# A change to a kernel

A Trainium2 kernel in raw Bass. Each change is traced through the code before it is run; then its result is given, and at the end why.

## The inputs

From the reference program:

~~~python
D_MODEL = 1024
BATCH = 1
SEQ = 2048
DEPTH = 1
D_MIX = D_MODEL
A_HEADS = 4
A_HEAD_DIM = 128
A_WIDTH = A_HEADS * A_HEAD_DIM
CONV_K = 4
CHUNK = 64
B_Q_HEADS = 8
B_KV_HEADS = 2
B_HEAD_DIM = 64
B_GROUP = B_Q_HEADS // B_KV_HEADS
B_WIDTH = B_Q_HEADS * B_HEAD_DIM
B_KV_WIDTH = B_KV_HEADS * B_HEAD_DIM
WINDOW = 128
BLOCK = 128
IN_SIZES = (A_WIDTH, A_WIDTH, A_WIDTH, A_WIDTH, A_HEADS, A_HEADS,
            B_WIDTH, B_KV_WIDTH, B_KV_WIDTH, B_WIDTH)
IN_COLS = sum(IN_SIZES)
DEEPNORM_ALPHA = (2 * DEPTH) ** 0.25
DEEPNORM_BETA = (8 * DEPTH) ** -0.25
LN_EPS = 1e-5
RMS_EPS = 1e-6
L2_EPS = 1e-6
kernel_name = "hybrid_deltanet_swa_sink_alibi_deepnorm"
_drawn_inputs = setup_inputs
def setup_inputs(seed: int = 0) -> dict:
    key = jax.random.key(seed)
    ks = jax.random.split(key, 10)
    x = jax.random.normal(ks[0], (BATCH, SEQ, D_MODEL), jnp.float32)
    col_scale = np.concatenate([
        np.ones(2 * A_WIDTH), np.full(A_WIDTH, DEEPNORM_BETA), np.ones(A_WIDTH + 2 * A_HEADS),
        np.ones(B_WIDTH + B_KV_WIDTH), np.full(B_KV_WIDTH, DEEPNORM_BETA), np.ones(B_WIDTH)]).astype(np.float32)
    w_in = jax.random.normal(ks[1], (DEPTH, D_MODEL, IN_COLS), jnp.float32) * (D_MODEL ** -0.5) * jnp.asarray(col_scale)
    conv_w = jax.random.normal(ks[2], (DEPTH, CONV_K, 3 * A_WIDTH), jnp.float32) * (CONV_K ** -0.5)
    a_log = jnp.log(jax.random.uniform(ks[3], (DEPTH, A_HEADS), jnp.float32, 1.0, 16.0))
    dt = jnp.exp(jax.random.uniform(ks[4], (DEPTH, A_HEADS), jnp.float32, math.log(1e-3), math.log(1e-1)))
    dt_bias = dt + jnp.log(-jnp.expm1(-dt))
    norm_w = 1.0 + 0.02 * jax.random.normal(ks[5], (DEPTH, A_HEAD_DIM), jnp.float32)
    sinks = 0.5 * jax.random.normal(ks[6], (DEPTH, B_Q_HEADS), jnp.float32)
    w_out = jax.random.normal(ks[7], (DEPTH, D_MIX, D_MODEL), jnp.float32) * (D_MIX ** -0.5) * DEEPNORM_BETA
    ln_g = 1.0 + 0.02 * jax.random.normal(ks[8], (DEPTH, D_MODEL), jnp.float32)
    ln_b = 0.02 * jax.random.normal(ks[9], (DEPTH, D_MODEL), jnp.float32)
    return {"x": x, "w_in": w_in, "conv_w": conv_w, "a_log": a_log, "dt_bias": dt_bias,
            "norm_w": norm_w, "sinks": sinks, "w_out": w_out, "ln_g": ln_g, "ln_b": ln_b}
def setup_inputs(seed=0):
    import zlib
    import numpy as np
    out = dict(_drawn_inputs(seed))
    spreads = {}
    factors = {'norm_w': 23.83, 'sinks': 36.698, 'ln_g': 8.98, 'ln_b': 8.558}
    for name, (base, spread) in spreads.items():
        noise = np.random.default_rng([zlib.crc32(name.encode()), seed]).standard_normal(out[name].shape)
        drawn = base * np.exp(spread * noise) if base else spread * noise
        out[name] = __import__('jax').numpy.asarray(drawn.astype(out[name].dtype))
    for name, factor in factors.items():
        out[name] = (out[name] * factor).astype(out[name].dtype)
    return out
~~~

## The kernel

This version passes the check below. Parts that the changes do not touch are left out, as marked.

~~~python
import math
from contextlib import ExitStack
import numpy as np
import concourse.bass as bass
from concourse import mybir
F32 = mybir.dt.float32
F32R = mybir.dt.float32r
U8 = mybir.dt.uint8
ALU = mybir.AluOpType
ACT = mybir.ActivationFunctionType
P = 128
T = 2048
D = 1024
KT = D // P
AH = 4
CONV = 4
UNIT = 512
SBS = T // UNIT
CH = UNIT // P
NT = T // P
LEVELS = 6
PAIRS = 4
BD = 64
ALPHA = 2.0 ** 0.25
LN_EPS, RMS_EPS, L2_EPS = 1e-5, 1e-6, 1e-6
MASKED = -(2.0 ** 100)
EXP_LN_SET = "natural_log_exp_and_others"
N_CONST = 10
LOWEST = -3.0e38
COPY_AT = {4: [[0], [], [1], [2, 3]], 2: [[], [], [0], [1]], 0: [[]] * 4}
SPLIT_PARTS = ((0, 0), (0, 1), (1, 0))
LEVEL_FILL = [[(0, 2), (1, 2)], [(1, 4)], [(1, 4)], [(1, 5)], [(1, 5)], [(1, 4)],
              [(2, 4)], [(2, 4)], [(2, 4)], [(2, 4)], [(2, 4)], []]
RAW_COPY_AT = (0, 2, 5)
START_FILL = (6, 8, 5, 3)
STEP_FILL = [([(2, 4)], [(3, 3)], [(3, 1)])] + [([(3, 2)], [(3, 3)], [(3, 1)])] * (CH - 1)
END_FILL = 2
CONV_AT = [[], [(0, 0), (0, 1)], [(0, 2), (0, 3)], [(1, 0), (1, 1)], [(1, 2), (1, 3)], []]
V_CONV_AT = [(0, 1), (1, 2), (1, 2), (1, 0)]
class Counter:
    def __init__(self, sem, per, start=0):
        self.sem, self.per, self.start = sem, per, start
    def at(self, slot, k):
        h, sb = slot
        return h * (SBS * self.per) + (self.start + sb * self.per + k)
def n_keys(j, s, i):
    return P if s == 0 and i == 0 else 2 * P
def next_slot(slot):
    h, sb = slot
    return (h, sb + 1) if sb < SBS - 1 else (h + 1, 0)
def build_layer(nc, xT, x, w_in, w_ba, conv_w, a_log, dt_bias, norm_w, sinks, w_out, ln_g, ln_b,
                c_tri, c_ident, c_masks, c_dist, c_slope, y_spill, g_rows, out):
    ctx = ExitStack()
    with ctx:
        def sb(name, shape, dt=F32):
            return ctx.enter_context(nc.sbuf_tensor(name, shape, dt))
        def sem(name):
            return ctx.enter_context(nc.semaphore(name))
        def counter(name, per):
            return Counter(sem(name), per)
        from_one = []
        def sem_from_one(name):
            from_one.append(sem(name))
            return from_one[-1]
        def counter_from_one(name, per):
            return Counter(sem_from_one(name), per, start=1)
        bank = [ctx.enter_context(nc.psum_tensor(f"bank{i}", [P, 512], F32)) for i in range(8)]
        dense_bank = bank[0:2]
        half_bank = bank[2:4]
        turn_bank = bank[4:6]
        xr = sb("xr", [P, 2, KT, T], F32R)
        w = sb("w", [P, 4, 2, KT, P], F32R)
        w_raw = sb("w_raw", [P, 2, KT * P])
        ident = sb("ident", [P, P])
        tri = sb("tri", [P, P])
        eps = sb("eps", [P, 2])
        closed = sb("closed", [P, P])
        masks = sb("masks", [P, 1 + LEVELS, P], U8)
        first, levels = masks[:, 0], masks[:, 1:]
        ones = sb("ones", [P, P])
        convw_all = sb("convw_all", [P, AH + 1, 3, CONV])
        convw = sb("convw", [P, 3, CONV])
        normw = sb("normw", [P, 1])
        dtb = sb("dtb", [P, AH])
        alog = sb("alog", [P, AH])
        ba_raw = sb("ba_raw", [P, KT, 2 * AH])
        ba_w = sb("ba_w", [P, 2, KT, 2 * AH], F32R)
        G_, EG, BETA, NBETA, EKD, EGT = range(6)
        cols_all = sb("cols_all", [P, AH, 6, NT])
        cols = sb("cols", [P, 6, NT])
        sums_sq = sb("sums_sq", [P, 2, CH])
        conv_in = sb("conv_in", [P, 3, CONV - 1 + UNIT])
        kq = sb("kq", [P, 2, 2, UNIT])
        v_ch = sb("v_ch", [P, UNIT])
        z_raw = sb("z_raw", [P, UNIT])
        gate = sb("gate", [P, UNIT])
        np_buf = sb("np_buf", [P, 2, CH, P])
        n_buf, p_buf = np_buf[:, 0], np_buf[:, 1]
        work = sb("work", [P, 8, CH, P])
        decay, pt, y_inv, t_inv, k_dec, beta_v, o_tok, o_scaled = (work[:, i] for i in range(8))
        x_stage = [work[:, 2 * i:2 * i + 2].rearrange("p a t n -> p a (t n)") for i in range(4)]
        state = sb("state", [P, P])
        resid = sb("resid", [P, P])
        v_new = sb("v_new", [P, P])
        q_state = sb("q_state", [P, P])
        y_out = sb("y_out", [P, 2, UNIT])
        masks_raw = y_out[:].rearrange("p a n -> p (a n)")[:, 0:(1 + LEVELS) * P]
        pre = gate[:, 0:7 * AH * NT].rearrange("p (a h t) -> p a h t", a=7, h=AH)
        ba_ch = work[0:2 * AH, 4:8].rearrange("p a t n -> p (a t n)")
        g_turned = work[0:AH * NT, 7, 0]
        ea = sb("ea", [P, AH])
        ln_ss = sb("ln_ss", [P, 2, CH])
        r_k = sb("r_k", [P, CH])
        rq2 = sb("rq2", [P, CH])
        col_s = sb("col_s", [P, CH])
        nb_rk = sb("nb_rk", [P, CH])
        w_ks = sb("w_ks", [P, CH])
        kd_s = sb("kd_s", [P, CH])
        ss_o = sb("ss_o", [P, CH])
        rms_in = sb("rms_in", [P, CH])
        rms_ln = sb("rms_ln", [P, CH])
        rms_sum = sb("rms_sum", [P, CH])
        o_scale = sb("o_scale", [P, CH])
        k_ch = work[:, 0:4].rearrange("p a t n -> p (a t n)")
        v_tok = work[:, 4:8].rearrange("p a t n -> p (a t) n")
        q_in = [kq[:, i, 0] for i in range(2)]
        z_in = [kq[:, i, 1] for i in range(2)]
        score = conv_in[:].rearrange("p a n -> p (a n)")[:, 0:4 * 256].rearrange("p (r h n) -> p r h n", r=2, h=2)
        p_turned = [np_buf[:, i] for i in range(2)]
        bias = z_raw[:].rearrange("p (h n) -> p h n", h=2)
        dist = cols_all[:].rearrange("p h c t -> p (h c t)")[:, 0:2 * P]
        SLOPE, SINK, NSINK = range(3)
        pair_all = sb("pair_all", [P, PAIRS, 3, 2])
        pair = sb("pair", [P, 3, 2])
        row_max = sb("row_max", [P, CH, 2])
        neg_max = sb("neg_max", [P, CH, 2])
        row_sum = sb("row_sum", [P, CH, 2])
        sink_in = sb("sink_in", [P, CH, 2])
        sink_exp = sb("sink_exp", [P, CH, 2])
        denom = sb("denom", [P, CH, 2])
        denom_inv = sb("denom_inv", [P, CH, 2])
        wo_rows = [xr[:, :, 2 * (k % 4):2 * (k % 4) + 2, (k // 4) * UNIT:(k // 4 + 1) * UNIT] for k in range(KT)]
        y_split = [xr[:, :, :, D + i * P:D + (i + 1) * P] for i in range(2)]
# ... lines 144 to 175 left out
        prep_ready = counter("prep_ready", 2)
# ... lines 177 to 202 left out
        g_turn_done = sem("g_turn_done")
        g_turned_ready = sem("g_turned_ready")
        g_stored = sem("g_stored")
        g_row_in = counter("g_row_in", 16)
# ... lines 207 to 263 left out
        def halves(buf):
            return [buf[:, 0:2], buf[:, 2:4]]
        def tiles(b, n=CH):
            return b[:, 0:n * P].rearrange("p (t n) -> p t n", n=P)
        def per_tile(col, n=CH):
            return col.unsqueeze(2).to_broadcast([P, n, P])
        def settle(engine):
            engine.sem_inc(passed[engine], 1)
        def dense(c, sbn, steps, place=None):
            place = c if place is None else place
            for s in steps:
                k, part = divmod(s, 3)
                wp, xp = SPLIT_PARTS[part]
                ins = nc.tensor.matmul(dense_bank[c % 2][:], w[:, place, wp, k, :],
                                       xr[:, xp, k, sbn * UNIT:(sbn + 1) * UNIT],
                                       start=(s == 0), stop=(s == 3 * KT - 1))
            return ins
        def count_b(unit, c):
            j, s = unit
            if type(j) is int and j == 0:
                return 64 + 4 * s + c + 1
            return j * 8 + (72 + 2 * s + c + 1)
        def next_tiles(j, s):
            nxt = next_slot((j, s))
            if type(j) is int and j == 0 and s < SBS - 1:
                return nxt, [(0, "k"), (1, "v"), (2, "q"), (3, "z")]
            if type(j) is int and j == PAIRS - 1 and s == SBS - 1:
                return nxt, []
            return nxt, [(0, "q"), (1, "z")]
        def attention_units(engine, program):
            for s in range(SBS):
                program(0, s)
            with engine.Fori(1, PAIRS - 1) as j:
                for s in range(SBS):
                    program(j, s)
            for s in range(SBS):
                program(PAIRS - 1, s)
        block = ctx.enter_context(nc.Block())
        @block.sync
        def _(sp):
            for one in from_one:
                sp.sem_inc(one, 1)
            def load_x(n):
                sbn, k2 = divmod(n, 4)
                if n >= 4:
                    sp.wait_ge(x_split, n - 3)
                sp.dma_start(x_stage[n % 4],
                             xT[2 * k2 * P:(2 * k2 + 2) * P, sbn * UNIT:(sbn + 1) * UNIT]
                             .rearrange("(k p) t -> p k t", p=P)).then_inc(x_in[n % 4], 16)
            def load_w(c, tile):
                sp.dma_start(w_raw[:, c % 2], tile).then_inc(w_landed[c % 2], 16)
# ... lines 315 to 323 left out
            for n in range(4, 16):
                load_x(n)
            sp.wait_ge(g_turned_ready, 1)
            sp.dma_start(g_rows[0:AH * NT], g_turned).then_inc(g_stored, 16)
            sp.dma_start(g_rows[AH * NT:(AH + 1) * NT], g_turned[0:NT]).then_inc(g_stored, 16)
            with sp.Fori(0, AH) as h:
                def load_next_w(c):
                    sp.wait_ge(w_ready, h * 4 + (4 + c - 1))
                    settle(sp)
                    load_w(c, w_in[bass.ds(h * 4 + (4 + c), 1)].rearrange("a p n -> (a p) n"))
                def store_y(s):
                    sp.wait_ge(y_out_ready.sem, y_out_ready.at((h, s), 1))
                    settle(sp)
                    sp.dma_start(y_spill[bass.ds(h, 1), :, s * UNIT:(s + 1) * UNIT].rearrange("a p n -> (a p) n"),
                                 y_out[:, s % 2]).then_inc(y_spilled[s % 2], 16)
# ... lines 339 to 348 left out
            def attention_unit(j, s):
                if s == 0 and not (type(j) is int and j == PAIRS - 1):
                    for c in range(2):
                        sp.wait_ge(w_ready, j * 2 + (19 + c))
                        settle(sp)
                        load_w(c, w_in[bass.ds(j * 2 + (20 + c), 1)].rearrange("a p n -> (a p) n"))
                if type(j) is int and j == PAIRS - 1:
                    for k in ((0, 1), (2, 3, 4, 5), (6, 7), ())[s]:
                        load_wo(k)
# ... lines 358 to 366 left out
            def load_wo(k):
                if k < 2:
                    sp.wait_ge(w_ready, 25 + k)
                else:
                    sp.wait_ge(wo_split, k - 1)
                sp.dma_start(w_raw[:, k % 2], w_out[k]).then_inc(w_landed[k % 2], 16)
            y_tiles = y_spill.rearrange("c p (t n) -> t p c n", n=P)
            def load_y_tile(t, i):
                sp.dma_start(y_tile[i], y_tiles[bass.ds(t, 1)].rearrange("a p c n -> (a p) c n")).then_inc(y_in[i], 16)
            def load_x_tile(t, i):
                sp.dma_start(x_tile[i], x[bass.ds(t * P, P)]).then_inc(xt_in[i], 16)
# ... lines 378 to 384 left out
            def store_tile(t2, i):
                t = t2 * 2 + i
                sp.wait_ge(shifted, t + 1)
                settle(sp)
                sp.dma_start(out[bass.ds(t * P, P)], res[i]).then_inc(out_sent[i], 16)
            with sp.Fori(0, NT // 2 - 1) as t2:
                for i in range(2):
                    sp.wait_ge(y_low, t2 * 2 + (i + 1))
                    settle(sp)
                    load_y_tile(t2 * 2 + (2 + i), i)
                for i in range(2):
                    sp.wait_ge(res_ready, t2 * 4 + (2 * i + 2))
                    settle(sp)
                    load_x_tile(t2 * 2 + (2 + i), i)
                for i in range(2):
                    store_tile(t2, i)
            for i in range(2):
                store_tile(NT // 2 - 1, i)
            for i in range(2):
                sp.wait_ge(out_sent[i], 16 * NT // 2 + 1)
        @block.gpsimd
        def _(pool):
            def split(c, landed, count):
                hi = w[:, c, 0].rearrange("p k n -> p (k n)")
                lo = w[:, c, 1].rearrange("p k n -> p (k n)")
                pool.wait_ge(w_landed[c % 2], landed)
                settle(pool)
                nc.gpsimd.tensor_scalar(hi, w_raw[:, c % 2], 1.0, None, ALU.mult).then_inc(w_high, 1)
                pool.wait_ge(w_high, count)
                nc.gpsimd.tensor_tensor(lo, w_raw[:, c % 2], hi, ALU.subtract).then_inc(w_ready, 1)
            for n in range(4):
                split(n, 16 * (n // 2 + 1), n + 1)
            pool.wait_ge(const_in, 16 * N_CONST)
            pool.wait_ge(x_split, 16)
            with pool.Fori(0, AH) as h:
                def clear_t(s):
                    pool.wait_ge(y_ready.sem, y_ready.at((h, s), 0))
                    settle(pool)
                    nc.gpsimd.tensor_copy(t_inv, ident[:].unsqueeze(1).to_broadcast([P, CH, P]))\
                        .then_inc(t_cleared.sem, 1)
                def split_next(c):
                    pool.wait_ge(dense_done.sem, dense_done.at((h, 3), c + 1))
                    split(c, h * 32 + 16 * (2 + c // 2 + 1), h * 4 + (4 + c + 1))
                clear_t(0)
                clear_t(1)
                clear_t(2)
                split_next(0)
                split_next(1)
                split_next(2)
                clear_t(3)
                split_next(3)
            for c in range(2):
                pool.wait_ge(dense_done.sem, count_b((0, SBS - 1), c))
                split(c, 16 * 11, 21 + c)
            with pool.Fori(1, PAIRS - 1) as j:
                for c in range(2):
                    pool.wait_ge(dense_done.sem, count_b((j, SBS - 1), c))
                    split(c, j * 16 + 16 * 11, j * 2 + (21 + c))
            for k in range(KT):
                pool.wait_ge(w_landed[k % 2], 16 * (14 + k // 2))
                pool.wait_ge(dense_done.sem, count_b((PAIRS - 1, k // 4), 1))
                raw = w_raw[:, k % 2].rearrange("p (a n) -> p a n", a=2)
                nc.gpsimd.tensor_scalar(wo_rows[k][:, 0], raw, 1.0, None, ALU.mult).then_inc(wo_high, 1)
                pool.wait_ge(wo_high, k + 1)
                nc.gpsimd.tensor_tensor(wo_rows[k][:, 1], raw, wo_rows[k][:, 0], ALU.subtract).then_inc(wo_split, 1)
            pool.wait_ge(gb_in, 32)
            with pool.Fori(0, NT // 2) as t2:
                for i in range(2):
                    pool.wait_ge(normed, t2 * 2 + (i + 1))
                    nc.gpsimd.tensor_tensor(res[i], res[i], gain, ALU.mult).then_inc(scaled, 1)
                    pool.wait_ge(scaled, t2 * 2 + (i + 1))
                    nc.gpsimd.tensor_tensor(res[i], res[i], shift, ALU.add).then_inc(shifted, 1)
        @block.tensor
        def _(pe):
            def project_first(c):
                pe.wait_ge(w_ready, c + 1)
                if c >= 2:
                    pe.wait_ge(raw_copied.sem, c - 1)
                for k2 in range(4):
                    pe.wait_ge(x_split, k2 + 1)
                    ins = dense(c, 0, range(6 * k2, 6 * k2 + 6))
                ins.then_inc(dense_done.sem, 1)
            project_first(0)
            project_first(1)
            pe.wait_ge(const_ready, 4)
            for sbn in range(SBS):
                pe.wait_ge(x_split, 4 * (sbn + 1))
                for n in range(24):
                    k, part = divmod(n, 3)
                    wp, xp = SPLIT_PARTS[part]
                    last = nc.tensor.matmul(bank[2 + sbn][0:2 * AH], ba_w[:, wp, k, :],
                                            xr[:, xp, k, sbn * UNIT:(sbn + 1) * UNIT], start=(n == 0), stop=(n == 23))
                last.then_inc(ba_projected, 1)
            project_first(2)
            for i in range(NT):
                pe.wait_ge(ba_copied, i // CH + 1)
                last = nc.tensor.transpose(bank[6][:, i * 8:(i + 1) * 8], ba_ch[:, i * P:(i + 1) * P],
                                           ident[0:2 * AH, 0:2 * AH])
            last.then_inc(ba_done, 1)
            project_first(3)
            pe.wait_ge(g_ready, 1)
            g_cols = pre[:, 5].rearrange("p h t -> p (h t)")
            nc.tensor.matmul(bank[3][:, 0:AH * NT], tri[:], g_cols, start=True, stop=True).then_inc(g_sums, 1)
            nc.tensor.matmul(bank[4][:, 0:AH * NT], ones[:], g_cols, start=True, stop=True).then_inc(g_sums, 1)
            pe.wait_ge(g_copied, 1)
            nc.tensor.transpose(bank[5][0:AH * NT, 0:P], pre[:, 2].rearrange("p h t -> p (h t)"), ident[:])\
                .then_inc(g_turn_done, 1)
            def turn_o(unit):
                pe.wait_ge(o_scaled_ready.sem, o_scaled_ready.at(unit, 1))
                for i in range(CH):
                    ins = nc.tensor.transpose(bank[6][:, i * P:(i + 1) * P], o_scaled[:, i], ident[:])
                ins.then_inc(ot_done.sem, 1)
            def slot_program(h, s):
                me = (h, s)
                nxt = next_slot(me)
                sbn = (s + 1) % SBS
                par = s % 2
                done = [0, 0, 0, 0]
                def fill(c, n):
                    a = done[c]
                    if a == 0:
                        if sbn == 0:
                            pe.wait_ge(w_ready, h * 4 + (4 + c + 1))
                        if c >= 2:
                            pe.wait_ge(raw_copied.sem, raw_copied.at(nxt, c - 1))
                        else:
                            pe.wait_ge(raw_copied.sem, raw_copied.at(me, c + 3))
                    ins = dense(c, sbn, range(a, a + n))
                    done[c] = a + n
                    if done[c] == 24:
                        ins.then_inc(dense_done.sem, 1)
                pe.wait_ge(prep_ready.sem, prep_ready.at(me, 1))
                if s > 0:
                    pe.wait_ge(o_ready.sem, o_ready.at(me, 0))
                    pe.wait_ge(state_ready.sem, state_ready.at(me, 0))
                for i in range(CH):
                    ins = nc.tensor.transpose(bank[5][:, i * P:(i + 1) * P], kq[:, par, 0, i * P:(i + 1) * P], ident[:])
                ins.then_inc(ktok_done.sem, 1)
                for i in range(CH):
                    ins = nc.tensor.transpose(bank[7][:, i * P:(i + 1) * P], kq[:, par, 1, i * P:(i + 1) * P], ident[:])
                ins.then_inc(qtok_done.sem, 1)
                for hf in range(2):
                    for i in range(2):
                        t = 2 * hf + i
                        ins = nc.tensor.matmul(half_bank[hf][:, i * 256:(i + 1) * 256],
                                               kq[:, par, 0, t * P:(t + 1) * P], kq[:, par, :, t * P:(t + 1) * P],
                                               start=True, stop=True)
                    ins.then_inc(kk_done.sem, 1)
                    if hf == 0 and s > 0:
                        turn_o((h, s - 1))
                fill(0, START_FILL[0])
                pe.wait_ge(prep_ready.sem, prep_ready.at(me, 2))
                pe.wait_ge(y_out_ready.sem, y_out_ready.at(me, 0))
                for i in range(CH):
                    ins = nc.tensor.transpose(bank[6][:, i * P:(i + 1) * P], v_ch[:, i * P:(i + 1) * P], ident[:])
                ins.then_inc(vtok_done.sem, 1)
                fill(0, START_FILL[1])
                for hf in range(2):
                    pe.wait_ge(zp_ready.sem, zp_ready.at(me, 2 * hf + 2))
                    for i in range(2):
                        ins = nc.tensor.transpose(half_bank[hf][:, i * P:(i + 1) * P], p_buf[:, 2 * hf + i], ident[:])
                    ins.then_inc(zt_done.sem, 1)
                fill(0, START_FILL[2])
                for hf in range(2):
                    pe.wait_ge(t1_ready.sem, t1_ready.at(me, hf + 1))
                    for i in range(2):
                        ins = nc.tensor.transpose(half_bank[hf][:, i * P:(i + 1) * P], t_inv[:, 2 * hf + i], ident[:])
                    ins.then_inc(y1_done.sem, 1)
                fill(0, START_FILL[3])
                for l in range(LEVELS):
                    for hf in range(2):
                        if l == 0:
                            pe.wait_ge(y1_copied.sem, y1_copied.at(me, hf + 1))
                        else:
                            pe.wait_ge(y_ready.sem, y_ready.at(me, 2 * (l - 1) + hf + 1))
                        for i in range(2):
                            t = 2 * hf + i
                            ins = nc.tensor.matmul(half_bank[hf][:, i * P:(i + 1) * P], n_buf[:, t], y_inv[:, t],
                                                   start=True, stop=True)
                        ins.then_inc(p_done.sem, 1)
                        if l > 0:
                            if l == 1:
                                pe.wait_ge(k_dec_ready.sem, k_dec_ready.at(me, 1))
                            for i in range(2):
                                ins = nc.tensor.transpose(turn_bank[hf][:, i * P:(i + 1) * P],
                                                          y_inv[:, 2 * hf + i], ident[:])
                            ins.then_inc(turn_done.sem, 1)
                    for c, n in LEVEL_FILL[2 * l]:
                        fill(c, n)
                    for hf in range(2):
                        pe.wait_ge(p_copied.sem, p_copied.at(me, 2 * l + hf + 1))
                        if l > 0:
                            pe.wait_ge(t_copied.sem, t_copied.at(me, 2 * (l - 1) + hf + 1))
                        for i in range(2):
                            t = 2 * hf + i
                            ins = nc.tensor.matmul(half_bank[hf][:, i * P:(i + 1) * P], t_inv[:, t], p_buf[:, t],
                                                   start=True, stop=True)
                        ins.then_inc(yy_done.sem, 1)
                    for c, n in LEVEL_FILL[2 * l + 1]:
                        fill(c, n)
                for i in range(CH):
                    if i == 0:
                        pe.wait_ge(beta_v_ready.sem, beta_v_ready.at(me, 1))
                        if s == 0:
                            pe.wait_ge(state_zeroed, h + 1)
                    pe.wait_ge(state_ready.sem, state_ready.at(me, i))
                    nc.tensor.matmul(bank[5][:, 0:P], kq[:, par, 0, i * P:(i + 1) * P], state[:],
                                     start=True, stop=True).then_inc(ks_done.sem, 1)
                    nc.tensor.matmul(bank[6][:, 0:P], kq[:, par, 1, i * P:(i + 1) * P], state[:],
                                     start=True, stop=True).then_inc(qs_done.sem, 1)
                    for c, n in STEP_FILL[i][0]:
                        fill(c, n)
                    if i == 0:
                        pe.wait_ge(y_ready.sem, y_ready.at(me, 2 * LEVELS))
                    pe.wait_ge(resid_ready.sem, resid_ready.at(me, i + 1))
                    nc.tensor.matmul(bank[5][:, 0:P], y_inv[:, i], resid[:], start=True, stop=True)\
                        .then_inc(tr_done.sem, 1)
                    for c, n in STEP_FILL[i][1]:
                        fill(c, n)
                    pe.wait_ge(v_new_ready.sem, v_new_ready.at(me, i + 1))
                    nc.tensor.matmul(bank[5][:, 0:P], k_dec[:, i], v_new[:], start=True, stop=True)\
                        .then_inc(kv_done.sem, 1)
                    nc.tensor.matmul(bank[7][:, 0:P], pt[:, i], v_new[:], start=True, stop=True)\
                        .then_inc(o_done.sem, 1)
                    for c, n in STEP_FILL[i][2]:
                        fill(c, n)
                fill(3, END_FILL)
                assert done == [24] * 4, done
                if s == SBS - 1:
                    turn_o(me)
            with pe.Fori(0, AH) as h:
                for s in range(SBS):
                    slot_program(h, s)
            def attention_unit(j, s):
                me = (j, s)
                nxt, kinds = next_tiles(j, s)
                todo = 24 * len(kinds)
                sbn = (s + 1) % SBS
                done = [0]
                def fill(n):
                    for _ in range(min(n, todo - done[0])):
                        c, step = divmod(done[0], 24)
                        if step == 0:
                            if sbn == 0:
                                pe.wait_ge(w_ready, j * 2 + (21 + c))
                            pe.wait_ge(raw_copied.sem, count_b(nxt, c) - 2)
                        ins = dense(c, sbn, [step], place=kinds[c][0])
                        done[0] += 1
                        if step == 23:
                            ins.then_inc(dense_done.sem, 1)
                first = type(j) is int and j == 0 and s == 0
                def scores(i):
                    qt = s * CH + i
                    k0 = max(qt - 1, 0) * P
                    n = (qt + 1) * P - k0
                    for hd in range(2):
                        rows = slice(hd * BD, (hd + 1) * BD)
                        if i >= 2:
                            pe.wait_ge(max_ready.sem, max_ready.at(me, 2 * (i - 2) + hd + 1))
                        nc.tensor.matmul(bank[2 + 2 * (i % 2) + hd][:, 0:n], q_in[s % 2][rows, i * P:(i + 1) * P],
                                         k_ch[rows, k0:k0 + n], start=True, stop=True).then_inc(score_done.sem, 1)
                def turn(i):
                    pe.wait_ge(p_scaled.sem, p_scaled.at(me, 2 * i + 2))
                    if i > 0:
                        pe.wait_ge(p_turned_ready.sem, p_turned_ready.at(me, i))
                    for hd in range(2):
                        for kb in range(1 if (s, i) == (0, 0) else 2):
                            q = 2 * hd + kb
                            ins = nc.tensor.transpose(bank[6][:, q * P:(q + 1) * P],
                                                      score[:, i % 2, hd, kb * P:(kb + 1) * P], ident[:])
                    ins.then_inc(p_turn_done.sem, 1)
                def values(i):
                    qt = s * CH + i
                    kbs = [0] if qt == 0 else [0, 1]
                    pe.wait_ge(p_turned_ready.sem, p_turned_ready.at(me, i + 1))
                    for hd in range(2):
                        for kb in kbs:
                            ins = nc.tensor.matmul(bank[7][hd * BD:(hd + 1) * BD, i * P:(i + 1) * P],
                                                   v_tok[:, max(qt - 1, 0) + kb, hd * BD:(hd + 1) * BD],
                                                   p_turned[i % 2][:, 2 * hd + kb],
                                                   start=(kb == kbs[0]), stop=(kb == kbs[-1]))
                    ins.then_inc(pv_done.sem, 1)
                if type(j) is int and j == 0 and s == 0:
                    pe.wait_ge(moved, 4)
                else:
                    pe.wait_ge(raw_copied.sem, count_b(me, 2 if (type(j) is int and j == 0) else 0))
                if not first:
                    pe.wait_ge(max_ready.sem, max_ready.at(me, 0))
                    pe.wait_ge(p_turned_ready.sem, p_turned_ready.at(me, 0))
                if type(j) is int and j == 0:
                    for i in range(CH):
                        ins = nc.tensor.transpose(bank[6][:, i * P:(i + 1) * P], v_ch[:, i * P:(i + 1) * P], ident[:])
                    ins.then_inc(vt_done.sem, 1)
                scores(0)
                scores(1)
                f = todo // 24 * 3
                fill(2 * f)
                if type(j) is int and j == 0:
                    pe.wait_ge(vt_copied.sem, s + 1)
                turn(0)
                scores(2)
                fill(f)
                if not first:
                    pe.wait_ge(y_b_ready.sem, y_b_ready.at(me, 0))
                values(0)
                turn(1)
                scores(3)
                fill(f)
                values(1)
                turn(2)
                fill(f)
                values(2)
                turn(3)
                fill(f)
                values(3)
                fill(96)
            attention_units(pe, attention_unit)
            pe.wait_ge(wo_split, KT)
            def project_tiles(t2, first):
                for i in range(2):
                    pe.wait_ge(y_low, t2 * 2 + (i + 1))
                    for half in range(2):
                        if not first:
                            pe.wait_ge(res_ready, t2 * 4 + (2 * i + half - 3))
                        for n in range(3 * KT):
                            k, part = divmod(n, 3)
                            wp, yp = SPLIT_PARTS[part]
                            ins = nc.tensor.matmul(bank[2 * i + half][:], y_split[i][:, yp, k],
                                                   wo_rows[k][:, wp, half],
                                                   start=(n == 0), stop=(n == 3 * KT - 1))
                        ins.then_inc(proj_done, 1)
            project_tiles(0, True)
            with pe.Fori(1, NT // 2) as t2:
                project_tiles(t2, False)
        @block.scalar
        def _(act):
            for dst, src in ((ident[:], c_ident), (tri[:], c_tri), (ba_raw[:], w_ba), (masks_raw, c_masks),
                             (convw_all[:, 0:AH], conv_w), (normw[:], norm_w),
                             (dtb[:], dt_bias), (alog[:], a_log),
                             (pair_all[:, :, SLOPE], c_slope), (pair_all[:, :, SINK], sinks)):
                act.dma_start(dst, src).then_inc(const_in, 16)
            act.preload_act_table_set(EXP_LN_SET)
            def x_high_part(n):
                sbn, k2 = divmod(n, 4)
                act.wait_ge(x_in[n % 4], 16 * (n // 4 + 1))
                nc.scalar.activation(xr[:, 0, 2 * k2:2 * k2 + 2, sbn * UNIT:(sbn + 1) * UNIT], x_stage[n % 4], ACT.Copy)\
                    .then_inc(x_high, 1)
            def copy_raw(unit, c):
                act.wait_ge(dense_done.sem, dense_done.at(unit, c + 1))
                dst = conv_in[:, c, CONV - 1:] if c < 3 else z_raw[:]
                nc.scalar.activation(dst, dense_bank[c % 2][:], ACT.Copy).then_inc(raw_copied.sem, 1)
            for n in range(8):
                x_high_part(n)
            copy_raw((0, 0), 0)
            for n in range(8, 10):
                x_high_part(n)
            copy_raw((0, 0), 1)
            for n in range(10, 16):
                x_high_part(n)
            copy_raw((0, 0), 2)
            act.wait_ge(const_in, 16 * N_CONST)
            nc.scalar.activation(ea[:], alog[:], ACT.Exp).then_inc(pre_act, 1)
            act.wait_ge(pre_dve, 4)
            nc.scalar.activation(pre[:, 2], pre[:, 1], ACT.Exp, scale=-1.0).then_inc(pre_act, 1)
            nc.scalar.activation(pre[:, 3], pre[:, 6], ACT.Exp, scale=-1.0).then_inc(pre_act, 1)
            act.wait_ge(pre_act, 2)
            nc.scalar.activation(pre[:, 4], pre[:, 2], ACT.Ln, bias=1.0).then_inc(pre_act, 1)
            copy_raw((0, 0), 3)
            act.wait_ge(g_diff, 2)
            nc.scalar.activation(cols_all[:, :, EG], cols_all[:, :, G_], ACT.Exp).then_inc(pre_act, 1)
            nc.scalar.activation(cols_all[:, :, EKD], pre[:, 4], ACT.Exp).then_inc(pre_act, 1)
            nc.scalar.activation(cols_all[:, :, EGT], bank[4][:, 0:AH * NT].rearrange("p (h t) -> p h t", h=AH),
                                 ACT.Exp).then_inc(pre_act, 1)
            def prepare(unit, s):
                kq_s = kq[:, s % 2].rearrange("p a n -> p (a n)")
                act.wait_ge(conv_ready.sem, conv_ready.at(unit, 2))
                nc.scalar.activation(kq_s, kq_s, ACT.Silu).then_inc(prep_ready.sem, 1)
                act.wait_ge(conv_ready.sem, conv_ready.at(unit, 3))
                nc.scalar.activation(v_ch[:], v_ch[:], ACT.Silu).then_inc(prep_ready.sem, 1)
            def load_g_row(unit, row):
                rows = g_rows[bass.ds(row, CH)].rearrange("t n -> (t n)")
                act.dma_start(decay.rearrange("p t n -> p (t n)"), rows.partition_broadcast(P)).then_inc(g_row_in.sem, 16)
            act.wait_ge(g_stored, 32)
            load_g_row((0, 0), 0)
            prepare((0, 0), 0)
            def slot_program(h, s):
                me = (h, s)
                nxt = next_slot(me)
                if s == 0:
                    act.preload_act_table_set(EXP_LN_SET)
                def squares(a, turned, src, dst):
                    act.wait_ge(turned.sem, turned.at(me, 1))
                    for i in range(CH):
                        nc.scalar.activation(dst[:, i], src[:, i * P:(i + 1) * P], ACT.Square,
                                             accum_out=sums_sq[:, a, i:i + 1]).then_inc(kq_ss_ready.sem, 1)
                squares(0, ktok_done, bank[5], n_buf)
                act.wait_ge(kq_ss_ready.sem, kq_ss_ready.at(me, CH))
                nc.scalar.activation(ln_ss[:, 0], sums_sq[:, 0], ACT.Ln, bias=eps[:, 0:1]).then_inc(ln_ready.sem, 1)
                act.wait_ge(ln_ready.sem, ln_ready.at(me, 1))
                nc.scalar.activation(r_k[:], ln_ss[:, 0], ACT.Exp, scale=-0.5).then_inc(rk_ready.sem, 1)
                squares(1, qtok_done, bank[7], p_buf)
                act.wait_ge(gdiff_ready.sem, gdiff_ready.at(me, CH))
                nc.scalar.activation(decay, decay, ACT.Exp).then_inc(decay_ready.sem, 1)
                act.wait_ge(kq_ss_ready.sem, kq_ss_ready.at(me, 2 * CH))
                nc.scalar.activation(ln_ss[:, 1], sums_sq[:, 1], ACT.Ln, bias=eps[:, 0:1]).then_inc(ln_ready.sem, 1)
                act.wait_ge(ln_ready.sem, ln_ready.at(me, 2))
                nc.scalar.activation(rq2[:], ln_ss[:, 1], ACT.Exp, scale=-1.0).then_inc(rk_ready.sem, 1)
                for hf in range(2):
                    act.wait_ge(y1_done.sem, y1_done.at(me, hf + 1))
                    nc.scalar.activation(halves(y_inv)[hf], tiles(half_bank[hf], 2), ACT.Copy)\
                        .then_inc(y1_copied.sem, 1)
                act.wait_ge(zp_ready.sem, zp_ready.at(me, 4))
                load_g_row(nxt, h * NT + (s + 1) * CH)
                for l in range(LEVELS):
                    for hf in range(2):
                        act.wait_ge(p_done.sem, p_done.at(me, 2 * l + hf + 1))
                        nc.scalar.activation(halves(p_buf)[hf], tiles(half_bank[hf], 2), ACT.Copy)\
                            .then_inc(p_copied.sem, 1)
                        if l > 0:
                            act.wait_ge(turn_done.sem, turn_done.at(me, 2 * (l - 1) + hf + 1))
                            nc.scalar.activation(halves(t_inv)[hf], tiles(turn_bank[hf], 2), ACT.Copy)\
                                .then_inc(t_copied.sem, 1)
                    if l in RAW_COPY_AT:
                        c = RAW_COPY_AT.index(l)
                        act.wait_ge(tail_saved.sem, tail_saved.at(me, c + 1))
                        copy_raw(nxt, c)
                act.wait_ge(y_out_ready.sem, y_out_ready.at(me, 0))
                act.wait_ge(raw_copied.sem, raw_copied.at(me, 4))
                nc.scalar.activation(gate[:], z_raw[:], ACT.Silu).then_inc(gate_ready.sem, 1)
                act.wait_ge(y_ready.sem, y_ready.at(me, 2 * LEVELS))
                prepare(nxt, s + 1)
                act.preload_act_table_set(EXP_LN_SET)
                act.wait_ge(small.sem, small.at(me, 5))
                nc.scalar.activation(rms_ln[:], rms_in[:], ACT.Ln, bias=eps[:, 0:1]).then_inc(rms_ln_ready.sem, 1)
                act.wait_ge(small.sem, small.at(me, 6))
                nc.scalar.activation(o_scale[:], rms_sum[:], ACT.Exp, scale=-0.5).then_inc(o_scale_ready.sem, 1)
                copy_raw(nxt, 3)
            with act.Fori(0, AH) as h:
                for s in range(SBS):
                    slot_program(h, s)
            act.wait_ge(y_out_ready.sem, y_out_ready.at((AH, 0), 0))
            act.wait_ge(prep_ready.sem, prep_ready.at((AH, 0), 2))
            act.wait_ge(raw_copied.sem, raw_copied.at((AH, 0), 4))
            act.wait_ge(g_row_in.sem, g_row_in.at((AH, 0), 16))
            act.wait_ge(tail_saved.sem, 3 * (SBS * AH + 1))
            nc.scalar.activation(k_ch[:, 0:UNIT], conv_in[:, 0, CONV - 1:], ACT.Copy).then_inc(moved, 1)
            nc.scalar.activation(v_ch[:], conv_in[:, 1, CONV - 1:], ACT.Copy).then_inc(moved, 1)
            nc.scalar.activation(q_in[0], conv_in[:, 2, CONV - 1:], ACT.Copy).then_inc(moved, 1)
            nc.scalar.activation(z_in[0], z_raw[:], ACT.Copy).then_inc(moved, 1)
            def attention_unit(j, s):
                me = (j, s)
                nxt, kinds = next_tiles(j, s)
                sn = (s + 1) % SBS
                def copy_next(c):
                    act.wait_ge(dense_done.sem, count_b(nxt, c))
                    kind = kinds[c][1]
                    if kind == "v":
                        act.wait_ge(vt_done.sem, s + 1)
                    dst = {"k": k_ch[:, sn * UNIT:(sn + 1) * UNIT], "v": v_ch[:], "q": q_in[sn % 2], "z": z_in[sn % 2]}[kind]
                    nc.scalar.activation(dst, dense_bank[c % 2][:], ACT.Copy).then_inc(raw_copied.sem, 1)
                for i in range(CH):
                    keys = slice(0, n_keys(j, s, i))
                    act.wait_ge(nmax_ready.sem, nmax_ready.at(me, i + 1))
                    for hd in range(2):
                        sc = score[:, i % 2, hd, keys]
                        nc.scalar.activation(sc, sc, ACT.Exp, bias=neg_max[:, i, hd:hd + 1],
                                             accum_out=row_sum[:, i, hd:hd + 1]).then_inc(exp_ready.sem, 1)
                    act.wait_ge(sink_in_ready.sem, sink_in_ready.at(me, i + 1))
                    nc.scalar.activation(sink_exp[:, i], sink_in[:, i], ACT.Exp).then_inc(sink_exp_ready.sem, 1)
                    if i == CH - 1:
                        if type(j) is int and j == 0 and s == 0:
                            act.wait_ge(moved, 4)
                        else:
                            act.wait_ge(raw_copied.sem, count_b(me, 3 if (type(j) is int and j == 0) else 1))
                            act.wait_ge(y_b_ready.sem, y_b_ready.at(me, 0))
                        nc.scalar.activation(gate[:], z_in[s % 2], ACT.Silu).then_inc(gate_b_ready.sem, 1)
                        act.preload_act_table_set(EXP_LN_SET)
                    for c in COPY_AT[len(kinds)][i]:
                        copy_next(c)
            attention_units(act, attention_unit)
            def high(t2, i):
                act.wait_ge(y_in[i], t2 * 16 + 16)
                nc.scalar.activation(y_split[i][:, 0], y_tile[i], ACT.Copy).then_inc(y_high, 1)
            def inverse_deviation(t2, i):
                act.wait_ge(moments_ready, t2 * 2 + (i + 1))
                nc.scalar.activation(ln_var[:], moments[:, 1:2], ACT.Ln, bias=eps[:, 1:2]).then_inc(var_ready, 1)
                act.wait_ge(var_ready, t2 * 2 + (i + 1))
                nc.scalar.activation(rstd[:], ln_var[:], ACT.Exp, scale=-0.5).then_inc(rstd_ready, 1)
            high(0, 0)
            high(0, 1)
# ... lines 875 to 883 left out
        def _(dve):
            def x_low_part(n):
                sbn, k2 = divmod(n, 4)
                at = (slice(2 * k2, 2 * k2 + 2), slice(sbn * UNIT, (sbn + 1) * UNIT))
                dve.wait_ge(x_high, n + 1)
                nc.vector.tensor_tensor(xr[:, 1, at[0], at[1]], x_stage[n % 4], xr[:, 0, at[0], at[1]], ALU.subtract)\
                    .then_inc(x_split, 1)
# ... lines 891 to 930 left out
            def conv_v(unit, s, piece):
                step, half = divmod(piece, 2)
                conv(unit, s, 2, step, (half * UNIT // 2, (half + 1) * UNIT // 2), piece)
# ... lines 934 to 972 left out
            dve.wait_ge(g_turn_done, 1)
            nc.vector.tensor_copy(g_turned, bank[5][0:AH * NT, 0:P]).then_inc(g_turned_ready, 1)
            dve.wait_ge(masks_ready, 1)
            dve.wait_ge(pre_act, 7)
            dve.wait_ge(pre_dve, 8)
            def gated(unit, s):
                h = unit[0]
                dve.wait_ge(ot_done.sem, ot_done.at(unit, 1))
                dve.wait_ge(gate_ready.sem, gate_ready.at(unit, 1))
                dve.wait_ge(y_spilled[s % 2], h * 32 + (16 * (s // 2) + 1))
                nc.vector.scalar_tensor_tensor(y_out[:, s % 2], bank[6][:], normw[:], gate[:], ALU.mult, ALU.mult)\
                    .then_inc(y_out_ready.sem, 1)
# ... lines 985 to 988 left out
                def next_conv(c, step):
                    conv(nxt, (s + 1) % SBS, c, step)
                v_pieces = iter(range(2 * CONV))
                def next_v_pieces(n):
                    for _ in range(n):
                        conv_v(nxt, (s + 1) % SBS, next(v_pieces))
# ... lines 995 to 1090 left out
            def attention_unit(j, s):
                me = (j, s)
                if s == 0:
# ... lines 1094 to 1099 left out
                    dve.wait_ge(bias_ready, j * 2 + 2)
                if type(j) is int and j == 0:
                    dve.wait_ge(vt_done.sem, s + 1)
                    nc.vector.tensor_copy(v_tok[:, s * CH:(s + 1) * CH], tiles(bank[6])).then_inc(vt_copied.sem, 1)
# ... lines 1104 to 1120 left out
                def normalise_scores(i):
                    n = n_keys(j, s, i)
                    dve.wait_ge(exp_ready.sem, exp_ready.at(me, 2 * i + 2))
                    dve.wait_ge(sink_exp_ready.sem, sink_exp_ready.at(me, i + 1))
                    nc.vector.tensor_tensor(denom[:, i], row_sum[:, i], sink_exp[:, i], ALU.add).then_inc(denom_step.sem, 1)
                    dve.wait_ge(denom_step.sem, denom_step.at(me, 2 * i + 1))
                    nc.vector.reciprocal(denom_inv[:, i], denom[:, i]).then_inc(denom_step.sem, 1)
                    dve.wait_ge(denom_step.sem, denom_step.at(me, 2 * i + 2))
                    for hd in range(2):
                        p = score[:, i % 2, hd, 0:n]
                        nc.vector.tensor_scalar(p, p, denom_inv[:, i, hd:hd + 1], None, ALU.mult).then_inc(p_scaled.sem, 1)
                def copy_turned(i):
                    blocks = 1 if n_keys(j, s, i) == P else 2
                    view = lambda a: a.rearrange("p (h k) n -> p h k n", k=2)[:, :, 0:blocks]
                    dve.wait_ge(p_turn_done.sem, p_turn_done.at(me, i + 1))
                    if i >= 2:
                        dve.wait_ge(pv_done.sem, pv_done.at(me, i - 1))
                    nc.vector.tensor_copy(view(p_turned[i % 2]), view(tiles(bank[6]))).then_inc(p_turned_ready.sem, 1)
# ... lines 1139 to 1157 left out
            def low(t2, i):
                dve.wait_ge(y_high, t2 * 2 + (i + 1))
                nc.vector.tensor_tensor(y_split[i][:, 1], y_tile[i], y_split[i][:, 0], ALU.subtract).then_inc(y_low, 1)
# ... lines 1161 to 1185 left out
ORDER = ["xT", "x", "w_in", "w_ba", "conv_w", "a_log", "dt_bias", "norm_w", "sinks", "w_out", "ln_g", "ln_b",
# ... lines 1187 to 1227 left out
def kernel(**inputs):
# ... lines 1229 to 1232 left out
    args = [nc.dram_tensor(n, arrays[n].shape, mybir.dt.from_np(arrays[n].dtype), kind="ExternalInput").ap()
            for n in ORDER]
    y_spill = nc.dram_tensor("y_spill", (KT, P, T), F32, kind="Internal").ap()
    out = nc.dram_tensor("out", (T, D), F32, kind="ExternalOutput").ap()
    g_rows = nc.dram_tensor("g_rows", ((AH + 1) * NT, P), F32, kind="Internal").ap()
# ... lines 1238 to 1241 left out
~~~

## The check

Each version is built for the chip and then run in the instruction-level simulator with its race detector on. The run must end, and the outputs must be finite and agree with the reference within bounds. A version can fail by a data race, a semaphore race, a deadlock, NaN or inf, wrong values, a read of memory that it has not written, or a refusal by the build. The simulator fills memory that was never written with NaN and refuses most reads of bytes that still belong to an earlier tile. The race detector takes semaphore waits and drains, with what follows from them, as order. Queue order serves between TensorE's matmuls and transposes, except in the row-tile case below; on another engine it does not order a compute instruction's write after an earlier compute instruction's read, whatever the distance. It also counts as data races, when nothing orders them, two engines on one PSUM bank and 32-partition quadrant, reads included; two matmuls from different row tiles of one tiling mode into one bank and quadrant; and two Pool instructions in which different Q7 cores both read or both write the same 16 partitions, the cores being counted from each operand's start partition. A wait on an engine's compute instruction covers its earlier compute instructions. Most reads of SBUF or PSUM bytes last written under another tensor's name are refused, padding included.

## Change 1, to the kernel above

~~~diff
--- before.py
+++ after.py
@@ -35,6 +35,7 @@
 START_FILL = (6, 8, 5, 3)
 STEP_FILL = [([(2, 4)], [(3, 3)], [(3, 1)])] + [([(3, 2)], [(3, 3)], [(3, 1)])] * (CH - 1)
 END_FILL = 2
+TURN_O_AFTER = 1
 CONV_AT = [[], [(0, 0), (0, 1)], [(0, 2), (0, 3)], [(1, 0), (1, 1)], [(1, 2), (1, 3)], []]
 V_CONV_AT = [(0, 1), (1, 2), (1, 2), (1, 0)]
 class Counter:
@@ -530,7 +531,7 @@
                                                kq[:, par, 0, t * P:(t + 1) * P], kq[:, par, :, t * P:(t + 1) * P],
                                                start=True, stop=True)
                     ins.then_inc(kk_done.sem, 1)
-                    if hf == 0 and s > 0:
+                    if hf == TURN_O_AFTER and s > 0:
                         turn_o((h, s - 1))
                 fill(0, START_FILL[0])
                 pe.wait_ge(prep_ready.sem, prep_ready.at(me, 2))
@@ -764,9 +765,9 @@
             def load_g_row(unit, row):
                 rows = g_rows[bass.ds(row, CH)].rearrange("t n -> (t n)")
                 act.dma_start(decay.rearrange("p t n -> p (t n)"), rows.partition_broadcast(P)).then_inc(g_row_in.sem, 16)
+            prepare((0, 0), 0)
             act.wait_ge(g_stored, 32)
             load_g_row((0, 0), 0)
-            prepare((0, 0), 0)
             def slot_program(h, s):
                 me = (h, s)
                 nxt = next_slot(me)
~~~

### Trace

1. Hunks in order.
 - Hunk 1 adds the constant `TURN_O_AFTER = 1`.
 - Hunk 2 moves `turn_o((h, s - 1))` from after the first kk half to after the second. It touches bank 6 (transposes), banks 2 and 3 (kk products), `o_scaled`, and semaphores `o_scaled_ready`, `ot_done`, `kk_done`.
 - Hunk 3 moves `prepare((0, 0), 0)` ahead of the `g_stored` wait and `load_g_row`. It touches `kq[:, 0]`, `v_ch`, `decay` (`work[:, 0]`), and semaphores `conv_ready`, `prep_ready`, `g_stored`, `g_row_in`.

2. Hunk 1: `hf` runs over 0 and 1, so `hf == TURN_O_AFTER` holds exactly once per slot. With `s > 0` the call is made for s = 1, 2, 3; `if s == SBS - 1: turn_o(me)` covers unit 3. That is four `ot_done` increments per head, as before.

3. Hunk 2, what the second kk half loses. For s = 1, PE formerly issued kk0 into bank 2, waited `o_scaled_ready.at((h,0),1)`, transposed into bank 6, then issued kk1 into bank 3. Now kk1 precedes that wait. Can kk1 overwrite bank 3 while another engine still reads slot 0's contents?
 - The last bank 3 writes in slot 0 are the l = 5 products `half_bank[hf]... t_inv[:, t], p_buf[:, t]`, counted by `yy_done`. Their consumer makes `y_ready`.
 - At i = 0 of the steps PE executes `pe.wait_ge(y_ready.sem, y_ready.at(me, 2 * LEVELS))`, that is 12 increments, covering both halves. ACT's copies of bank 3 are covered by `p_copied.at(me, 12)` before the last yy product.
 - In the rest of the slot, steps and fills use banks 5, 6, 7, 0 and 1. Bank 3 is therefore free under waits older than the one passed over. Bank 2 already relied on the same `y_ready` wait for kk0. The DVE reader itself lies in the left-out part of `slot_program`; the printed semaphore protocol is what closes this.

4. kk1's operands are `kq[:, par]`, read after `prep_ready.at(me, 1)`, at the top of the slot. `kq` for the other parity is rewritten in later slots; nothing there follows from `o_scaled_ready`. Closed by the `prep_ready` wait.

5. Bank 6 in the new place: does it meet a reader or a second writer? The qs product of the previous slot's step 3 was its last content. `o_ready.at(me, 0)` at the top and `o_scaled_ready` inside `turn_o` still precede the transposes. The next writer is the v transposes, after `pe.wait_ge(y_out_ready.sem, y_out_ready.at(me, 0))`; `gated` makes that increment on the very instruction reading bank 6. Order kept.

6. Does the later `turn_o` close a cycle? `gated` waits `ot_done`. That now needs kk1 issued first, but kk1 sits behind no additional wait. The `o_scaled_ready` chain needs `o_scale`, which ACT makes in slot s - 1 after `small` reaches 6; formerly it had to come without kk1 of slot s, so it cannot require it. A DVE wait for kk1 ahead of `gated` is met as well, since kk1 is earlier. No cycle. `kk_done` is raised only by PE, in the same number and order; waits of the threshold kind are merely met sooner.

7. Hunk 3, progress. ACT now waits `conv_ready.at((0,0),2)` and 3 before `load_g_row`. Could the (0,0) convolution need the g row?
 - `conv` calls for the first unit are left out. In the loop, `next_conv` and `next_v_pieces` handle `nxt`, so unit (0,0) must be convolved in the prologue.
 - After the left-out lines 934 to 972, DVE waits `g_turn_done`, writes `g_turned`, then waits `pre_act` 7, all issued by ACT before `prepare`, and enters the loop region. A g-row wait before `g_turned_ready` would already be circular in the passing kernel: `g_turned_ready` → SP stores → `g_stored` → `load_g_row`. After it, the printed prologue has no such wait.
 - `copy_raw((0, 0), 0..3)` precede `prepare` too. Nothing that `g_stored` needs comes after `prepare` on ACT. Progress holds.

8. Hunk 3, memory. `prepare` runs Silu in place on `kq[:, 0]` and `v_ch`. Did `g_stored` protect these? `g_turned` is `work[0:64, 7, 0]`, `ba_ch` is in `work[:, 4:8]`, `pre` is in `gate`; none alias `kq` or `v_ch`. Written bytes come from DVE, ordered by the two `conv_ready` waits. The Silu instructions are ordinary ACT work on SBUF.

9. `load_g_row` writes `work[:, 0]`, which was `x_stage[0]`. Its `act.wait_ge(g_stored, 32)` still stands directly before it, so the DMA is issued no earlier relative to the staging readers. The first `decay` Exp still waits `gdiff_ready`. `g_row_in` and `prep_ready` counts are unchanged.

10. Tables: the Trainium skill's ScalarE page says a load is put before every activation that needs one; `slot_program` at s = 0 also preloads `EXP_LN_SET` after `prepare`. No stale table follows.

11. Forecast: no fault is found. The riskiest new access is kk1 into bank 3 ahead of `o_scaled_ready`, closed by `y_ready.at(me, 2 * LEVELS)` in the previous slot. The remaining doubt is the unseen DVE code around `conv` and the kk consumer. A pass is expected.

Verdict before the run: it passes the check (chance of passing: 92 in 100).

### Result

The version failed with a data race.

~~~text
PsumBankConflict: PSUM bank conflict (core 0): PE WRITE(bank5) and the earlier DVE READ(bank5) both use PSUM bank 5, partitions 0-31, and nothing orders them: the earlier instruction is DVE instruction #63 and engine PE is only synchronized with DVE instructions through #62.
Prior Instruction I-5369 : DVE TensorCopy wait:S[g_turn_done]>=1 out=[dt.float32@work_set+3584:[[4096, 64], [1, 128]]] in=[dt.float32@bank5_set:[[512, 64], [1, 128]]]  update:S[g_turned_ready]++1
Current Instruction I-857 :  PE Matmult wait:S[prep_ready]>=R[PE_tmp_854] out=[dt.float32@bank5_set:[[512, 128], [1, 128]]] in=[dt.float32@ident_set:[[128, 128], [1, 128]], dt.float32@kq_set:[[2048, 128], [1, 128]]] start_tensor_calc=True stop_tensor_calc=True is_transpose=True tile_size=(128, 128) tile_position=(0, 0) 
~~~

## Trying a fix

PE's matmult I-857 is a `kq` transpose into `bank[5]` in `slot_program`, waiting on `prep_ready`. DVE instruction #63, I-5369, reads bank 5 into `g_turned` and raises `g_turned_ready`; PE is synchronized with DVE only through #62. Before the change, the order ran from `g_turned_ready` through SP's stores, `g_stored`, ACT's wait and then `prepare` to `prep_ready`. Hunk 3 moved `prepare((0, 0), 0)` ahead of `act.wait_ge(g_stored, 32)`, so `prep_ready` now implies only `conv_ready` and earlier work. PE needs the copy's completion before its first slot. A PE wait on `g_turned_ready` supplies exactly that and leaves ACT's early `prepare` in place. Banks 3 and 4 keep their cover: ACT's `g_diff` wait likely covers bank 3, and it and ACT's bank 4 Exp precede `prepare`.

~~~diff
--- before.py
+++ after.py
@@ -614,4 +614,5 @@
                 if s == SBS - 1:
                     turn_o(me)
+            pe.wait_ge(g_turned_ready, 1)
             with pe.Fori(0, AH) as h:
                 for s in range(SBS):
~~~

The wait orders DVE's bank 5 read before every slot transpose. The printed producer raises `g_turned_ready` once, after PE's earlier `g_turn_done`, so the wait closes no cycle and changes no count. SP's wait on the same semaphore is unaffected. The remaining risk is another order that `g_stored` gave, hidden in left-out DVE code, or a DVE reader behind the moved `turn_o`; both look unlikely. Chance of passing: 92 in 100.

The patched version passed the check.

The run confirms that PE's wait on `g_turned_ready` closes the reported pair and that no further fault shows; the patched version was not run on a chip. The patch cures the fault and keeps all three hunks. It restores an order the passing kernel had, so only PE's freedom to start slot (0, 0) before the copy goes. The cover named for bank 3, the `g_diff` wait, rests on left-out lines. No run tested hunk 2 alone.

## Why change 1 failed

The deciding rule, in the check and in the Trainium skill's PSUM page, is that a TensorE write and a VectorE access on one bank and quadrant must be ordered. Before the change, ACT's `g_stored` wait ahead of `prepare` gave that order. The page says the hardware does not arbitrate: an overlap raises an error and mostly gives the reader wrong data. So a chip is exposed; how often the two meet is not run.

The trace in hindsight. Step 8 went wrong. It asked "Did `g_stored` protect these?" only for `kq[:, 0]` and `v_ch`, the SBUF bytes that the moved Silus touch. It assumed that a wait guards only the operands of the instruction next to it. The increments that `prepare` makes also release PE, so what PE does after `prep_ready` had to be checked.

Step 1 had already left bank 5 out of hunk 3's list. Step 7 wrote down the very chain, `g_turned_ready` → SP stores → `g_stored` → `load_g_row`, but used it only to look for a deadlock. Following `prep_ready.at(me, 1)` to the transposes into `bank[5]`, and asking who last read that bank, would have led to the printed `tensor_copy` into `g_turned`. No printed PE wait before slot (0, 0) covers that copy.

Step 11 consequently named the kk1 write to bank 3 as the riskiest access. The report names no pair from that move, and the patched version passes with hunk 2 in place. Step 4 also has a slip that does no harm here: the other parity of `kq` is rewritten in the same slot, by `prepare(nxt, s + 1)` among others, not in later slots.

To carry over. When an instruction that signals another engine moves above a wait, list what the signalled engine does next and check whether that wait was the only order, through a chain of engines, between those accesses and earlier ones that conflict with them. Between compute instructions of two engines that means, in SBUF, the same bytes with at least one write, and in PSUM any access, read or write, to the same bank and quadrant; the check names further cases within one engine.
